# A change to a kernel

A Trainium2 kernel in Tile for eight cores. Each change is traced through the code before it is run; then its result is given, and at the end why.

## The inputs

From the reference program:

~~~python
D_MODEL = 1024
BATCH = 1
SEQ = 1024
DEPTH = 1
GRID_W = 64
CTX_LEN = 256
N_HEADS = 8
N_KV_HEADS = 2
HEAD_DIM = 128
Q_GROUP = N_HEADS // N_KV_HEADS
ATTN_WIDTH = N_HEADS * HEAD_DIM
KV_WIDTH = N_KV_HEADS * HEAD_DIM
ROPE_AXIS_DIM = HEAD_DIM // 2
ROPE_THETA = 10000.0
Q_BLOCK = 128
D_HYENA = D_MODEL // 2
HYENA_ORDER = 2
FILTER_EMB_DIM = 33
FILTER_HIDDEN = 64
FILTER_INNER = 2
DECAY_TARGET = 1e-2
FAST_DECAY_PCT = 0.3
SLOW_DECAY_PCT = 1.5
N_BRANCHES = 2
D_FF = 2816
CONV_W = 3
RMS_EPS = 1e-6
PROJ_WIDTH = ATTN_WIDTH + 2 * KV_WIDTH + (HYENA_ORDER + 1) * D_HYENA + N_BRANCHES * D_MODEL
N_MOD = 6
kernel_name = 'hybrid_gqa_hyena_convffn_prefix_dit'
_first_inputs = setup_float32
~~~

The reference program's inputs, by name, type and shape, before any split over the cores:

~~~text
x: bfloat16 [1, 1024, 1024]
c: bfloat16 [1, 1024]
ctx: bfloat16 [1, 256, 1024]
c_ctx: bfloat16 [1024]
w_mod: bfloat16 [1, 1024, 6144]
b_mod: bfloat16 [1, 6144]
norm1_w: bfloat16 [1, 1024]
norm2_w: bfloat16 [1, 1024]
w_in: bfloat16 [1, 1024, 5120]
b_in: bfloat16 [1, 5120]
q_norm_w: bfloat16 [1, 128]
k_norm_w: bfloat16 [1, 128]
hy_conv_w: bfloat16 [1, 3, 1536]
hy_conv_b: bfloat16 [1, 1536]
filt_w1: bfloat16 [1, 33, 64]
filt_b1: bfloat16 [1, 64]
filt_w_inner: bfloat16 [1, 2, 64, 64]
filt_b_inner: bfloat16 [1, 2, 64]
filt_freq: bfloat16 [1, 64]
filt_w_out: bfloat16 [1, 64, 2048]
hy_skip: bfloat16 [1, 2, 512]
w_attn_out: bfloat16 [1, 1024, 1024]
w_hy_out: bfloat16 [1, 512, 1024]
w_o: bfloat16 [1, 1024, 1024]
b_o: bfloat16 [1, 1024]
w_up: bfloat16 [1, 1024, 5632]
b_up: bfloat16 [1, 5632]
ffn_conv_w: bfloat16 [1, 3, 5632]
ffn_conv_b: bfloat16 [1, 5632]
w_down: bfloat16 [1, 2816, 1024]
b_down: bfloat16 [1, 1024]
final_norm_w: bfloat16 [1024]
~~~

## The kernel

This version passes the check below. Parts that the changes do not touch are left out, as marked.

~~~python
import math
from contextlib import ExitStack
import numpy as np
import ml_dtypes
import concourse.bass as bass
from concourse import mybir
from concourse.kernels.custom_comms.operand import DstId, remote_transfer
from concourse.libnrt import PhysicalAddress, get_dma_mask_from_physical, logical_to_physical_core_id
from concourse.kernels.custom_comms.mesh import tile_mesh_allgather_device, tile_mesh_alltoall_device
AF = mybir.ActivationFunctionType
OP = mybir.AluOpType
AX = mybir.AxisListType
BF = mybir.dt.bfloat16
F32 = mybir.dt.float32
ET = mybir.EngineType
G8 = [list(range(8))]
# ... lines 17 to 65 left out
def kernel(tc, ins, outs):
    nc = tc.nc
    V, S, T, P = nc.vector, nc.scalar, nc.tensor, nc.gpsimd
# ... lines 69 to 72 left out
    sb = es.enter_context(tc.sbuf_pool(name="sb", bufs=1))
# ... lines 74 to 80 left out
    ld = nc.sync.dma_start
# ... lines 82 to 90 left out
    es.enter_context(tc.manual_schedule(engines={ET.PE, ET.Activation, ET.DVE, ET.Pool, ET.SP}))
# ... lines 92 to 95 left out
    mhalf = sb.tile([128, 8], F32, name="mhalf")
    V.memset(mhalf[:], -0.5)
    warm = sb.tile([128, 1], F32, name="warm")
    crow = sb.tile([2, 128], BF, name="crow")
    ld(out=crow[0:1], in_=ins["c"][0:1, :])
    P.dma_start(out=crow[1:2], in_=ins["c_ctx"][:].unsqueeze(0))
# ... lines 102 to 111 left out
    P.dma_start(out=fw1b[0:33, 0], in_=ins["filt_w1"][0])
    P.dma_start(out=fw1b[:, 1:3], in_=ins["filt_w_inner"][0].rearrange("j a b -> a j b"))
    P.dma_start(out=prh[0:1, 0:64], in_=ins["filt_freq"][0:1])
    P.dma_start(out=prh[1:2, 0:64], in_=ins["filt_b1"][0:1])
    P.dma_start(out=prh[2:4, 0:64], in_=ins["filt_b_inner"][0])
    zT = mid.tile([33, 1024], F32, name="zT", tag="h8")
    P.dma_start(out=zT[:], in_=K["z"][:])
    S.activation(out=warm[:], in_=mhalf[:, 0:1], func=AF.Tanh)
    xb = sb.tile([128, 1024], BF, name="xb")
    ld(out=xb[:], in_=ins["x"][0])
    cxb = mid.tile([32, 1024], BF, name="cxb", tag="b2", bufs=4)
    ld(out=cxb[:], in_=ins["ctx"][0])
    prow = sb.tile([64, 128], BF, name="prow")
    ld(out=prow[0:8], in_=ins["norm1_w"][0].rearrange("(k p) -> k p", p=128))
    ld(out=prow[8:16], in_=ins["norm2_w"][0].rearrange("(k p) -> k p", p=128))
    ld(out=prow[16:64], in_=ins["b_mod"][0].rearrange("(k p) -> k p", p=128))
    wkv = sb.tile([128, 8, 512], BF, name="wkv", tag="W10")
    for k in range(0, 8, 2):
        ld(out=wkv[:, k:k + 2], in_=ins["w_in"][0, 128 * k:128 * k + 256, 1024:1536].rearrange("(k p) c -> p k c", p=128))
    rope = mid.tile([128, 2, 128], F32, name="rope", tag="rope")
    ld(out=rope[:], in_=K["rope"][bass.ds(pid * 128, 128)])
    wn = mid.tile([128, 2, 128], BF, name="wn")
    ld(out=wn[:, 1], in_=ins["k_norm_w"][0:1].to_broadcast([128, 128]))
    ld(out=wn[:, 0], in_=ins["q_norm_w"][0:1].to_broadcast([128, 128]))
    brow = sb.tile([10, 512], BF, name="brow")
    ld(out=brow[0:10], in_=ins["b_in"][0].rearrange("(r c) -> r c", c=512))
    wq = sb.tile([128, 8, 1024], BF, name="wq", tag="B16")
# ... lines 139 to 150 left out
    sc_ = "j (s c) -> j s c"
    ld(out=prl[0:1].rearrange(sc_, s=2), in_=bin_h[0:2, ch].unsqueeze(0))
    ld(out=prl[2:5].rearrange(sc_, s=2), in_=cw_h[:, 0:2, ch])
    ld(out=prl[8:9].rearrange(sc_, s=2), in_=cb_h[0:2, ch].unsqueeze(0))
    ld(out=prl[1:2, 0:64], in_=bin_h[2:3, ch])
    ld(out=prl[5:8, 0:64], in_=cw_h[:, 2, ch])
    ld(out=prl[9:10, 0:64], in_=cb_h[2:3, ch])
    wout = mid.tile([64, 4, 64], BF, name="wout")
    ld(out=wout[:], in_=ins["filt_w_out"][0].rearrange("a (q c) -> a q c", q=4)[:, :, ch])
    dec = mid.tile([128, 8, 2, 64], BF, name="dec", tag="dec")
    ld(out=dec[:], in_=K["dec"][bass.ds(pid, 1)].rearrange("o p a b c -> (o p) a b c"))
    rot = mid.tile([128, 4, 2, 4], F32, name="rot")
    ld(out=rot[:], in_=K["rot"][:])
    skip = mid.tile([128, 2, 64], BF, name="skip")
    for o in range(2):
        ld(out=skip[:, o], in_=ins["hy_skip"][0, o:o + 1, ch].to_broadcast([128, 64]))
# ... lines 167 to 172 left out
        ld(out=wmod2[:, 512 * j:512 * j + 512], in_=ins["w_mod"][0, :, 2048 + 512 * j:2560 + 512 * j])
# ... lines 174 to 180 left out
    ld(out=perm[:], in_=K["perm"][bass.ds(pid, 1)].rearrange("o p a b -> (o p) a b"))
# ... lines 182 to 184 left out
    ld(out=frow[0:6], in_=ins["ffn_conv_w"][0].rearrange("j (a c) -> (j a) c", a=2)[:, fsl])
    ld(out=frow[6:8], in_=ins["ffn_conv_b"][0].rearrange("(a c) -> a c", a=2)[:, fsl])
    ld(out=frow[8:10], in_=ins["b_up"][0].rearrange("(a c) -> a c", a=2)[:, fsl])
    def bias_mm(dst, r, n, start, idt=ident, kr=10):
        T.matmul(dst, idt[0:kr, r:r + 1].to_broadcast([kr, n]), brow[0:kr, :], start=start, stop=not start)
    def rstd(dst, ss, n, inv):
        p = ss.shape[0]
        V.tensor_scalar(out=dst, in0=ss, scalar1=inv, scalar2=1e-6, op0=OP.mult, op1=OP.add)
        P.tensor_tensor(out=dst, in0=dst, in1=mhalf[0:p, 0:n], op=OP.pow)
    hp = []
    for g in range(2):
        hp.append(mid.tile([128, 1026], F32, name=f"hp{g}", tag=f"hp{g}"))
        P.memset(hp[g][:, 0:1], 0.0)
        P.memset(hp[g][:, 1025:1026], 0.0)
# ... lines 199 to 205 left out
    S.activation(out=cth[:, 0:2], in_=cps[:, 0:2], func=AF.Tanh, scale=0.5)
    S.activation(out=warm[:], in_=mhalf[:, 0:1], func=AF.Sin)
    V.tensor_scalar(out=cth[:, 2:4], in0=cth[:, 0:2], scalar1=0.5, scalar2=0.5, op0=OP.mult, op1=OP.add)
    cT = sb.tile([128, 2], BF, name="cT")
    V.tensor_tensor(out=cT[:], in0=cps[:, 0:2], in1=cth[:, 2:4], op=OP.mult)
# ... lines 211 to 216 left out
    V.tensor_copy(out=msb[:], in_=mps[:, 0:32])
# ... lines 218 to 221 left out
        V.tensor_copy(out=fw1[0:33, 0], in_=fw1b[0:33, 0])
        V.tensor_copy(out=fw1[:, 1:3], in_=fw1b[:, 1:3])
        php = mmt("php", BF, [128, 1024])
        T.transpose(php[:, 0:4], prh, ident[0:4, 0:4])
        V.tensor_copy(out=hcol[:, 0:4], in_=php[:, 0:4])
        V.tensor_scalar(out=fsc[:, 0:1], in0=hcol[0:64, 0:1], scalar1=1.0 / (2 * math.pi), scalar2=None, op0=OP.mult)
        V.tensor_tensor(out=fsc[:, 1:4], in0=hcol[0:64, 1:4], in1=fsc[:, 0:1].to_broadcast([64, 3]), op=OP.mult)
# ... lines 229 to 233 left out
    def mlp_mm(l):
        kk = 33 if l == 0 else 64
        cur = mlp["x"]
        mlp["ps"] = [mmt(f"fps{l}{n}") for n in range(2)]
        for n in range(2):
            T.matmul(mlp["ps"][n][0:64, :], fw1[0:kk, l], cur[0:kk, 512 * n:512 * n + 512], start=True, stop=True)
    def mlp_act(l):
        mlp["y"] = [mid.tile([64, 512], F32, name=f"fy{l}{n}", tag="fy", bufs=2) for n in range(2)]
        for n in range(2):
            S.activation(out=mlp["y"][n][:], in_=mlp["ps"][n][0:64, :], func=AF.Identity, scale=fsc[:, 0:1], bias=fsc[:, 1 + l:2 + l])
    def mlp_red(l, n):
        y = mlp["y"][n]
        y2 = mid.tile([64, 512], F32, name=f"fz{l}{n}", tag="fz", bufs=1)
        V.tensor_scalar(out=y2[:], in0=y[:], scalar1=MAGIC, scalar2=MAGIC, op0=OP.add, op1=OP.subtract)
        V.tensor_tensor(out=y[:], in0=y[:], in1=y2[:], op=OP.subtract)
    def mlp_sin(l, n):
# ... lines 250 to 252 left out
        dst = nxt[0:64, 512 * n:512 * n + 512] if l < 2 else hid[:, 514 * n:514 * n + 512]
        S.activation(out=dst, in_=mlp["y"][n][:], func=AF.Sin, scale=6.283185)
# ... lines 255 to 258 left out
    st = sb.tile([128, 8], F32, name="st")
# ... lines 260 to 262 left out
    with tc.collective(replica_groups=G8, shared_outs=[mall[:]], sems=1) as cc:
        cc.remote_dma_broadcast_einops(mall[:], msb[:], remote_sem=cc.sems[0], repeat="R p f -> S p R f")
        S.activation(out=xn[:], in_=xb[:], func=AF.Square, accum_out=st[:, 0:1])
        S.activation(out=cxn[:], in_=cxb[:], func=AF.Square, accum_out=st[0:32, 1:2])
        rstd(st[:, 2:3], st[:, 0:1], 1, 1.0 / 1024)
        rstd(st[0:32, 3:4], st[0:32, 1:2], 1, 1.0 / 1024)
        pcp = mmt("pcp", BF, [128, 1024])
        T.transpose(pcp[:, 0:64], prow[:], ident[0:64, 0:64])
        V.tensor_copy(out=col[:], in_=pcp[:, 0:64])
        V.tensor_scalar(out=xn[:], in0=xb[:], scalar1=st[:, 2:3], scalar2=None, op0=OP.mult)
        V.tensor_scalar(out=cxn[:], in0=cxb[:], scalar1=st[0:32, 3:4], scalar2=None, op0=OP.mult)
# ... lines 274 to 281 left out
        cc.wait_inc(cc.sems[0], 16, acquire=[mall[:]])
# ... lines 283 to 286 left out
    V.reduce_sum(out=mv[:].rearrange("p j k b -> p (j k b)"), in_=mall[:].rearrange("p r f -> p f r"), axis=AX.X)
    V.tensor_tensor(out=mvf, in0=mvf, in1=col[:, 16:32].unsqueeze(2).to_broadcast([128, 16, 2]), op=OP.add)
    A1 = sb.tile([128, 8, 2], F32, name="A1")
    V.scalar_tensor_tensor(out=A1[:], in0=mv[:, 1], scalar=1.0, in1=col[:, 0:8].unsqueeze(2).to_broadcast([128, 8, 2]), op0=OP.add, op1=OP.mult)
    for k in range(4):
        S.activation(out=hTx[1][:, k, :], in_=xtp[1][:, k, :], func=AF.Identity, scale=A1[:, 4 + k, 0:1], bias=mv[:, 0, 4 + k, 0:1])
        V.tensor_scalar(out=hTx[0][:, k, :], in0=xtp[0][:, k, :], scalar1=A1[:, k, 0:1], scalar2=mv[:, 0, k, 0:1], op0=OP.mult, op1=OP.add)
    htmp = mid.tile([128, 8, 32], F32, name="htmp", tag="fz", bufs=1)
    V.tensor_tensor(out=htmp[:], in0=ctp[:, :, 0:32], in1=A1[:, :, 1:2].to_broadcast([128, 8, 32]), op=OP.mult)
    V.tensor_tensor(out=hTc[:], in0=htmp[:], in1=mv[:, 0, :, 1:2].to_broadcast([128, 8, 32]), op=OP.add)
# ... lines 297 to 302 left out
        V.scalar_tensor_tensor(out=TB[:, i, 0], in0=rope[:, 0], scalar=sc, in1=wn[:, i], op0=OP.mult, op1=OP.mult)
# ... lines 304 to 308 left out
    def rope_mul(src, nh, i, t):
        w = nh * 128
        t1, t2 = t[:, 0:w], t[:, 512:512 + w]
        V.tensor_tensor(out=t1.rearrange("p (h d) -> p h d", d=128), in0=src.rearrange("p (h d) -> p h d", d=128),
                        in1=TB[:, i, 0:1, :].to_broadcast([128, nh, 128]), op=OP.mult)
        s4 = src.rearrange("p (h a b) -> p h a b", h=nh, b=2)
# ... lines 315 to 319 left out
    def head_ss(src, dst, nh, p):
        for h in range(nh):
            junk = mid.tile([128, 128], BF, name=f"jk{nxt_i()}", tag="jk", bufs=1)
            S.activation(out=junk[0:p, :], in_=src[:, 128 * h:128 * h + 128], func=AF.Square, accum_out=dst[:, h:h + 1])
# ... lines 324 to 331 left out
    with tc.collective(replica_groups=G8, shared_outs=[hTall[0][:], hTall[1][:], kva[:]], sems=2) as cc:
        cc.remote_dma_broadcast_einops(hTall[0][:], hTx[0][:].rearrange("p k t -> p (k t)"), remote_sem=cc.sems[0], repeat="R p f -> S p R f")
        cc.remote_dma_broadcast_einops(hTall[1][:], hTx[1][:].rearrange("p k t -> p (k t)"), remote_sem=cc.sems[0], repeat="R p f -> S p R f")
# ... lines 335 to 354 left out
        S.activation(out=kvown[:, 256:512], in_=kvps[:, 256:512], func=AF.Copy)
        V.tensor_tensor(out=t1, in0=t1, in1=t2, op=OP.add)
# ... lines 357 to 360 left out
        S.activation(out=kcn[:, 256:512], in_=kvcps[0:32, 256:512], func=AF.Copy)
        V.tensor_tensor(out=kn[:].rearrange("p (h d) -> p h d", d=128), in0=t1.rearrange("p (h d) -> p h d", d=128),
                        in1=kss[:, 2:4].unsqueeze(2).to_broadcast([128, 2, 128]), op=OP.mult)
        rstd(kcst[:, 2:4], kcst[:, 0:2], 2, 1.0 / 128)
        V.tensor_tensor(out=kcq[:].rearrange("p (h d) -> p h d", d=128), in0=kvcps[0:32, 0:256].rearrange("p (h d) -> p h d", d=128),
                        in1=wn[0:32, 1:2, :].to_broadcast([32, 2, 128]), op=OP.mult)
        V.tensor_tensor(out=kcn[:, 0:256].rearrange("p (h d) -> p h d", d=128), in0=kcq[:].rearrange("p (h d) -> p h d", d=128),
                        in1=kcst[:, 2:4].unsqueeze(2).to_broadcast([32, 2, 128]), op=OP.mult)
# ... lines 369 to 374 left out
        V.tensor_copy(out=kvown[:, 0:256], in_=ktp[:, 0:256])
        V.tensor_copy(out=kvown[:, 512:640], in_=ktp[:, 256:384])
        cc.remote_dma_broadcast_einops(kva[:], kvown[:], remote_sem=cc.sems[1], repeat="R p f -> S p R f")
# ... lines 378 to 383 left out
        def q_copy(n):
            S.activation(out=qsb[:, 512 * n:512 * n + 512], in_=qps[n][:], func=AF.Copy)
        qpend = {}
        def q_post(n, part):
            sl = slice(512 * n, 512 * n + 512)
            if part == 0:
                qpend[n] = rope_mul(qsb[:, sl], 4, 0, tq)
            else:
                t1, t2 = qpend[n]
                V.tensor_tensor(out=qn[:, sl], in0=t1, in1=t2, op=OP.add)
# ... lines 394 to 397 left out
        def q_T(n):
# ... lines 399 to 401 left out
            S.activation(out=qT[:, 512 * n:512 * n + 512], in_=qtp[:, 0:512], func=AF.Copy)
# ... lines 403 to 417 left out
        S.activation(out=warm[:], in_=mhalf[:, 0:1], func=AF.Exp)
        cc.wait_inc(cc.sems[1], 16, acquire=[kva[:]])
        cc.wait_inc(cc.sems[0], 32, acquire=[hTall[0][:], hTall[1][:]])
    kcT = mid.tile([128, 2, 2, 256], BF, name="kcT", tag="kcT")
    V.tensor_copy(out=kcT[:].rearrange("p a b (r t) -> p (a b) r t", r=8),
                  in_=kva[:, :, 512:640].rearrange("p r (q t) -> p q r t", q=4))
# ... lines 424 to 426 left out
    def cols(o, s):
        c0 = o + 256 * (s % 2) + (s % 4) // 2
        return slice(c0, c0 + 255, 2)
# ... lines 430 to 439 left out
    def taps_post(t2):
# ... lines 441 to 447 left out
        P.tensor_tensor(out=hs[:, 0, 2 * t2:2 * t2 + 2], in0=a_, in1=b_, op=OP.add)
        V.tensor_tensor(out=hs[:, 1, 2 * t2:2 * t2 + 2], in0=a_, in1=b_, op=OP.subtract)
    skf = mid.tile([128, 128], F32, name="skf")
    fbx = {}
    def mk_fb():
        FB = fbx["FB"] = mid.tile([128, 4, 8, 128], BF, name="FB", tag="F8")
        P.tensor_tensor(out=FB[:, :, 0], in0=hs[:, 0, 0:4], in1=hs[:, 0, 4:8], op=OP.add)
        V.tensor_tensor(out=FB[:, :, 1], in0=hs[:, 1, 0:4], in1=hs[:, 1, 4:8], op=OP.add)
        V.tensor_tensor(out=FB[:, :, 2], in0=hs[:, 0, 0:4], in1=hs[:, 0, 4:8], op=OP.subtract)
        V.tensor_tensor(out=FB[:, :, 3], in0=hs[:, 1, 0:4], in1=hs[:, 1, 4:8], op=OP.subtract)
        V.tensor_scalar(out=skf[:], in0=skip[:].rearrange("p o c -> p (o c)"), scalar1=1.0 / (2 * L), scalar2=None, op0=OP.mult)
        V.tensor_scalar(out=FB[:, :, 4:8], in0=FB[:, :, 0:4], scalar1=-1.0, scalar2=None, op0=OP.mult)
# ... lines 460 to 466 left out
    def filt(ph):
# ... lines 468 to 478 left out
        for lh in range(2):
            m1 = mid.tile([128, 128], F32, name=f"m1_{ph}{lh}", tag="m1", bufs=4)
            S.activation(out=m1[:], in_=kps[:, 256 * lh:256 * lh + 128], func=AF.Copy, scale=rot[:, ph, lh, 2:3])
            m1s.append(m1)
        pend["filt", ph] = kps, m1s
    def filt_post(ph):
        kps, m1s = pend["filt", ph]
        m2s = []
        for lh in range(2):
            m2 = mid.tile([128, 128], F32, name=f"m2_{ph}{lh}", tag="m2", bufs=2)
            m2s.append(m2)
            V.scalar_tensor_tensor(out=m2[:], in0=kps[:, 256 * lh:256 * lh + 128], scalar=rot[:, ph, lh, 0:1], in1=skf[:], op0=OP.mult, op1=OP.add)
        for i, ms in ((0, m2s), (1, m1s)):
            for lh in range(2):
                V.scalar_tensor_tensor(out=Kt[:, i, ph, lh], in0=kps[:, 256 * lh + 128:256 * lh + 256], scalar=rot[:, ph, lh, 1 + 2 * i:2 + 2 * i], in1=ms[lh][:], op0=OP.mult, op1=OP.add)
    uT = mid.tile([128, 8, 192], BF, name="uT")
    hu, htm = {}, {}
    def stream_mm(g, h):
# ... lines 497 to 503 left out
        pend["st", g, h] = hps
# ... lines 505 to 507 left out
    def stream_ev(g, h):
        o, n = ((0, 128), (128, 64))[g]
        hps, p = pend["st", g, h], hu[g]
        S.activation(out=p[0:n, 1 + 512 * h:513 + 512 * h], in_=hps[0:n, :], func=AF.Identity, bias=hcol[0:n, 4 + g:5 + g])
        if h == 0:
            htm[g] = t4(f"hc{g}")
        P.tensor_scalar(out=htm[g][0:n, 512 * h:512 * h + 512], in0=p[0:n, 1 + 512 * h:513 + 512 * h], scalar1=hcol[0:n, 7 + 3 * g:8 + 3 * g],
                        scalar2=hcol[0:n, 12 + g:13 + g], op0=OP.mult, op1=OP.add)
    def stream_conv(g):
# ... lines 517 to 521 left out
        V.scalar_tensor_tensor(out=tmp[0:n, :], in0=p[0:n, 0:1024], scalar=w[0], in1=tmp[0:n, :], op0=OP.mult, op1=OP.add)
        V.scalar_tensor_tensor(out=u[0:n, 0:512], in0=p[0:n, 2:514], scalar=w[2], in1=tmp[0:n, 0:512], op0=OP.mult, op1=OP.add)
        V.scalar_tensor_tensor(out=u[0:n, 1023:511:-1], in0=p[0:n, 514:1026], scalar=w[2], in1=tmp[0:n, 512:1024], op0=OP.mult, op1=OP.add)
        hu[g] = u
    def stream_T(g):
# ... lines 527 to 531 left out
        S.activation(out=uT[:, :, o:o + n], in_=utp[:], func=AF.Copy)
    hy = {}
    def mkX(o):
        z = uT[:, :, 128:192] if o == 0 else hy["zn"][:]
        X = mid.tile([128, 4, 4, 64], BF, name=f"X{o}", tag="X", bufs=1)
        V.tensor_tensor(out=X[:, :, 0], in0=z[:, 0:4], in1=z[:, 4:8], op=OP.add)
        V.tensor_tensor(out=X[:, :, 2], in0=z[:, 0:4], in1=z[:, 4:8], op=OP.subtract)
        V.tensor_scalar(out=X[:, 2:4, 1], in0=X[:, 2:4, 2], scalar1=-1.0, scalar2=None, op0=OP.mult)
        V.tensor_scalar(out=X[:, 2:4, 3], in0=X[:, 2:4, 0], scalar1=-1.0, scalar2=None, op0=OP.mult)
# ... lines 541 to 555 left out
    def prod(o):
# ... lines 557 to 561 left out
        V.tensor_tensor(out=pr[:, 0], in0=a, in1=kc, op=OP.mult)
        V.tensor_tensor(out=pr[:, 1], in0=b, in1=ks, op=OP.mult)
        V.tensor_tensor(out=Y[:, 0, :, 1::-1, :], in0=pr[:, 0], in1=pr[:, 1], op=OP.add)
        V.tensor_tensor(out=pr[:, 2], in0=b, in1=kc, op=OP.mult)
        V.tensor_tensor(out=pr[:, 3], in0=a, in1=ks, op=OP.mult)
        V.tensor_tensor(out=Y[:, 1, :, 1::-1, :], in0=pr[:, 2], in1=pr[:, 3], op=OP.subtract)
        V.tensor_scalar(out=Y[:, :, :, 2], in0=Y[:, :, :, 0], scalar1=-1.0, scalar2=None, op0=OP.mult)
        hy["Y"] = Y
    def inv(o):
        Y = hy["Y"]
        yps = mmt(f"y{o}")
        for tau in range(4):
            for ph in range(4):
                for pm in range(2):
# ... lines 576 to 580 left out
                    T.matmul(yps[:, 128 * tau:128 * tau + 128], dft[:, pm, ph, 128 * tau:128 * tau + 128], pair(Y[:, pm, ph], i, j),
                             start=(ph == 0 and pm == 0), stop=(ph == 3 and pm == 1))
        yv = yps[:].rearrange("p (t e c) -> p t e c", t=4, e=2)
        db = hy["db"] = mid.tile([128, 4, 64], F32, name=f"db{o}", tag="rope")
        S.activation(out=db[:], in_=yv[:, :, 1], func=AF.Copy)
        hy["y"] = yps[:].rearrange("p (t e c) -> p t e c", t=4, e=2)
    def gate(o):
# ... lines 588 to 592 left out
        V.tensor_tensor(out=zn[:, 0:4], in0=y[:, :, 0], in1=db[:], op=OP.add)
        V.tensor_tensor(out=zn[:, 4:8], in0=y[:, :, 0], in1=db[:], op=OP.subtract)
# ... lines 595 to 607 left out
    def gatep(n):
# ... lines 609 to 614 left out
        S.activation(out=gt[0][:, 512 * n:512 * n + 512], in_=gps[:], func=AF.Tanh, scale=0.5)
# ... lines 616 to 629 left out
    def score_post(h):
# ... lines 631 to 635 left out
        S.activation(out=pe[:], in_=sc[:, 0:1280], func=AF.Exp, scale=rq[:, h:h + 1], bias=mx[:, 1:2], accum_out=mx[:, 2:3])
# ... lines 637 to 642 left out
    def ptrans(h):
# ... lines 644 to 646 left out
        for half in range(2):
# ... lines 648 to 651 left out
            S.activation(out=PT[:, 5 * half:5 * half + 5, :].rearrange("p a b -> p (a b)"), in_=ptp[:, 0:640], func=AF.Copy)
        ovs[h] = ptp[:, 768:1024].bitcast(F32)
    def pv(h):
# ... lines 655 to 660 left out
        S.activation(out=ob[:], in_=ovs[h], func=AF.Copy, scale=mx[:, 3:4])
    def o_T(h0, h1):
# ... lines 663 to 665 left out
        S.activation(out=oT[:, h0:h1].rearrange("p a b -> p (a b)"), in_=otp[:, 0:128 * (h1 - h0)], func=AF.Copy)
    def mod2_mm():
# ... lines 668 to 670 left out
        S.activation(out=msb2[:], in_=mps2[:, 0:32], func=AF.Copy)
# ... lines 672 to 680 left out
    woo = sb.tile([128, 8, 1024], BF, name="woo", tag="B16")
    fnw = sb.tile([128, 1024], BF, name="fnw")
    def ld_w1():
# ... lines 684 to 687 left out
        ld(out=fnw[:], in_=ins["final_norm_w"][:].unsqueeze(0).to_broadcast([128, 1024]))
# ... lines 689 to 692 left out
    def ffn_cols():
# ... lines 694 to 699 left out
        V.tensor_tensor(out=fcb[:], in0=fcol[:, :, 0:2], in1=fcol[:, :, 2:4], op=OP.add)
        V.tensor_tensor(out=fcb[:], in0=fcb[:], in1=fcol[:, :, 4:6], op=OP.add)
        V.tensor_tensor(out=fcb[:], in0=fcb[:], in1=fcol[:, :, 8:10], op=OP.mult)
        V.tensor_tensor(out=fcb[:], in0=fcb[:], in1=fcol[:, :, 6:8], op=OP.add)
# ... lines 704 to 715 left out
    def mk_grow(i, fac):
# ... lines 717 to 719 left out
        for n in range(2):
# ... lines 721 to 725 left out
            S.activation(out=grw[0][:, i, 512 * n:512 * n + 512], in_=gp[:], func=AF.Copy, scale=fac)
    def mul_wo(ks):
        for k in ks:
            P.tensor_tensor(out=woo[:, k], in0=woo[:, k], in1=grw[0][:, 0], op=OP.mult)
    def fold_x():
        t_ = t4("xpb")
        P.tensor_tensor(out=t_[:], in0=bob[:], in1=grw[0][:, 0], op=OP.mult)
        P.tensor_tensor(out=t_[:], in0=t_[:], in1=t_[:], op=OP.add)
        P.tensor_tensor(out=t_[:], in0=t_[:], in1=xb[:], op=OP.add)
        P.tensor_copy(out=xb[:], in_=t_[:])
        P.tensor_tensor(out=xl[:], in0=t_[:], in1=xb[:], op=OP.subtract)
    def fold_dn():
        for j in range(3):
            m = (128, 128, 96)[j]
            P.tensor_tensor(out=wdn[0:m, j], in0=wdn[0:m, j], in1=grw[0][0:m, 1], op=OP.mult)
        P.tensor_tensor(out=grw[0][:, 1], in0=grw[0][:, 1], in1=bob2[0][:], op=OP.mult)
# ... lines 742 to 745 left out
    def mod2_ag():
        tile_mesh_allgather_device(tc, mall2[:], msb2[:], "R p f -> S p R f", replica_groups=G8)
    def mod2_post():
        V.reduce_sum(out=mv2[:].rearrange("p j k -> p (j k)"), in_=mall2[:].rearrange("p r f -> p f r"), axis=AX.X)
        V.tensor_tensor(out=mv2[:].rearrange("p j k -> p (j k)"), in0=mv2[:].rearrange("p j k -> p (j k)"), in1=col[:, 32:64], op=OP.add)
        V.scalar_tensor_tensor(out=A2[:], in0=mv2[:, 2], scalar=1.0, in1=col[:, 8:16], op0=OP.add, op1=OP.mult)
# ... lines 752 to 761 left out
    def a2a_send():
        hya.append(mid.tile([128, 2, 8, 64], BF, name="hya", tag="why"))
        with tc.collective(replica_groups=G8, shared_outs=[hya[0][:]], sems=1) as cc:
            for par in range(2):
                cc.remote_dma_broadcast_einops(hya[0][:, par], hy["zs"][:, par], remote_sem=cc.sems[0], rearrange="R P S F -> S P R F")
            cc.wait_inc(cc.sems[0], 32, acquire=[hya[0][:]])
# ... lines 768 to 777 left out
    def hyena_cols():
        plp = mmt("plp", BF, [128, 1024])
        T.transpose(plp[:, 0:10], prl, ident[32:42, 32:42])
        S.activation(out=hcol[:, 4:14], in_=plp[:, 0:10], func=AF.Copy)
# ... lines 782 to 790 left out
    S.activation(out=vctx[:].rearrange("p a b c -> p (a b c)"), in_=vcp[:, 0:512], func=AF.Copy)
# ... lines 792 to 807 left out
        if h0 == 0:
            aop.extend(mmt(f"aop{n}") for n in range(2))
        for n in range(2):
            for h in range(h0, h1):
                T.matmul(aop[n][:], oT[:, h], wao[h // 4][:, h % 4, 512 * n:512 * n + 512], start=(h == 0), stop=(h == 7))
    hyx, mixh = {}, []
    def hyp_mm():
        hyx["ps"] = hyp = cur_ps[0].tile([128, 1536], F32, name="hyp", tag="sc", bufs=1)
        for q in range(4):
            for par in range(2):
                T.matmul(hyp[:, 128 * q:128 * q + 128], hya[0][:, par, 2 * q:2 * q + 2].rearrange("p a b -> p (a b)"), perm[:, par], start=(par == 0), stop=(par == 1))
        hyT = hyx["T"] = mid.tile([128, 4, 128], BF, name="hyT", tag="rope")
        V.tensor_copy(out=hyT[:].rearrange("p a b -> p (a b)"), in_=hyp[:, 0:512])
    def hop_mm(n):
        if n == 0:
            mixh.append(mid.tile([128, 1024], BF, name="mixh", tag="kcT"))
        hop = hyx["ps"][:, 512 + 512 * n:1024 + 512 * n]
        for q in range(4):
            T.matmul(hop, hyx["T"][:, q], who[0][:, q, 512 * n:512 * n + 512], start=(q == 0), stop=(q == 3))
    def hop_post():
        for n in range(2):
            V.scalar_tensor_tensor(out=mixh[0][:, 512 * n:512 * n + 512], in0=gt[0][:, 1024 + 512 * n:1536 + 512 * n], scalar=1.0,
                                   in1=hyx["ps"][:, 512 + 512 * n:1024 + 512 * n], op0=OP.add, op1=OP.mult)
    SLOT = [
        [[(stream, 1, 1)], [(taps, 2), (taps, 3), (taps_post, 2), (taps_post, 3), (q_post, 1, 1), (stream, 0, 0), mod2_mm, mod2_ag]],
        [[mk_fb, (q_T, 1), (stream, 0, 1)], [(filt, 0), (stream_conv, 1), (filt, 1)]],
        [[(filt_post, 0), (filt_post, 1), (filt, 2)], [(filt, 3), (filt_post, 2), (stream_T, 1), (mkX, 0), (filt_post, 3)]],
        [[(fwd, 0), (prod, 0)], [(gatep, 0), (gatep, 1), ld_w2, mod2_post, mk_hb, (mk_grow, 0, 0.5), fold_x, (mul_wo, range(8)), (stream_conv, 0)]],
        [[(inv, 0), (o_T, 0, 4), (stream_T, 0), (gate, 0), (mkX, 1)], [(gatep, 2)]],
        [[(fwd, 1), (prod, 1)], [(gatep, 3), ld_who, ld_ffn, ld_bd, (mk_grow, 1, 1.0)]],
        [[(inv, 1), (gate, 1), a2a_send], [(aop_mm, 0, 4), (o_T, 4, 7), ffn_cols]],
        [[(aop_mm, 4, 7)], [hyp_mm, fold_dn, (hop_mm, 0), (hop_mm, 1), hop_post]],
    ]
    for h in range(8):
        if h < 7:
            score_mm(h + 1)
        ptrans(h)
        if h == 0:
            stream_ev(1, 0)
        if h < 7:
            score_post(h + 1)
        else:
            recip(7)
        seq(*SLOT[h][0])
        pv(h)
        seq(*SLOT[h][1])
    o_T(7, 8)
    aop_mm(7, 8)
    mixb = mid.tile([128, 1024], BF, name="mixb", tag="b2", bufs=4)
    for n in range(2):
        sl = slice(512 * n, 512 * n + 512)
        V.scalar_tensor_tensor(out=mixb[:, sl], in0=gt[0][:, sl], scalar=1.0, in1=aop[n][:], op0=OP.add, op1=OP.mult)
    es_ps.close()
    es_ps = ExitStack()
    cur_ps[0], cur_ps[1] = es_ps.enter_context(tc.psum_pool(name="psC", bufs=1, reuse_waits="tile")), 8
    wop = [mmt(f"wop{n}") for n in range(2)]
    for n in range(2):
        sl = slice(512 * n, 512 * n + 512)
        T.matmul(wop[n][:], ident[:], xb[:, sl], start=True, stop=False)
        T.matmul(wop[n][:], ident[:], xl[:, sl], start=False, stop=False)
    mixT = mid.tile([128, 1024], BF, name="mixT", tag="b2", bufs=4)
    for n in range(2):
        mtp = mmt(f"mtp{n}")
        for k in range(4 * n, 4 * n + 4):
            for i, m_ in enumerate((mixh[0], mixb)):
                T.matmul(mtp[:, 128 * (k % 4):128 * (k % 4) + 128], m_[:, 128 * k:128 * k + 128], ident[:], start=(i == 0), stop=(i == 1))
        S.activation(out=mixT[:, 512 * n:512 * n + 512], in_=mtp[:, 0:512], func=AF.Copy)
    x2 = mid.tile([128, 1024], BF, name="x2", tag="b2", bufs=4)
    xnew = sb.tile([128, 1024], F32, name="xnew")
    def xnew_add(n):
        sl = slice(512 * n, 512 * n + 512)
        V.tensor_tensor(out=xnew[:, sl], in0=wop[n][:], in1=grw[0][:, 1, sl], op=OP.add)
    sqj = mid.tile([128, 512], BF, name="sqj", tag="X")
    for n in range(2):
        for k in range(4):
            T.matmul(wop[n][:], mixT[:, 128 * k:128 * k + 128], woo[:, k, 512 * n:512 * n + 512], start=False, stop=False)
    for n in range(2):
        sl = slice(512 * n, 512 * n + 512)
        for k in range(4, 8):
            T.matmul(wop[n][:], mixT[:, 128 * k:128 * k + 128], woo[:, k, sl], start=False, stop=(k == 7))
# ... lines 888 to 895 stand in the diff
            V.tensor_copy(out=x2[:, sl], in_=wop[n][:])
    jps = mmt("jps")
    def spin(n):
        for _ in range(n):
            T.matmul(jps[:], ident[:], xb[:, 0:512], start=True, stop=True)
    spin(6)
    dg = mid.tile([128, 128], BF, name="dg", tag="jk", bufs=1)
    V.tensor_scalar(out=dg[:], in0=ident[:], scalar1=st[:, 7:8], scalar2=None, op0=OP.mult)
    h2 = [sb.tile([128, 2, 128], BF, name=f"h2{i}") for i in range(4)]
    h2a = [sb.tile([128, 2, 8, 256], BF, name=f"h2a{i}", tag=f"D{i}") for i in range(2)]
    h2all = [h2a[i // 2][:, i % 2] for i in range(4)]
    xnew_add(1)
    with tc.collective(replica_groups=G8, shared_outs=h2all, sems=4) as cc:
        for n in range(2):
            x2p = mmt(f"x2p{n}", F32, [128, 4, 128])
            for k in range(4 * n, 4 * n + 4):
                T.matmul(x2p[:, k % 4], x2[:, 128 * k:128 * k + 128], dg[:], start=True, stop=True)
            for i in range(2 * n, 2 * n + 2):
                for k in range(2 * i, 2 * i + 2):
                    if n:
                        S.activation(out=h2[i][:, k % 2], in_=x2p[:, k % 4], func=AF.Identity, scale=A2[:, k:k + 1], bias=mv2[:, 1, k:k + 1])
                    else:
# ... lines 918 to 923 stand in the diff
    h2v = [h2all[k // 2].rearrange("p r (k t) -> p r k t", k=2)[:, :, k % 2] for k in range(8)]
    es_ps.close()
    fs = es.enter_context(tc.sbuf_pool(name="fs", bufs=1, reuse_waits="tile"))
    ps2 = es.enter_context(tc.psum_pool(name="ps2", bufs=1, reuse_waits="tile"))
    def pst(name):
        return ps2.tile([128, 512], F32, name=name, tag="up", bufs=8)
    MS = (128, 128, 96)
    acts = {}
    def up(j):
        m = MS[j]
        pss = [[pst(f"ups{j}{a}{h}") for h in range(2)] for a in range(2)]
        if j:
            order = [(a, k, h) for h in range(2) for a in range(2) for k in range(8)]
        else:
            order = [(a, k, h) for k0 in (0, 2) for a in range(2) for k in (k0, k0 + 1) for h in range(2)]
            order += [(a, k, h) for h in range(2) for a in range(2) for k in range(4, 8)]
        for a, k, h in order:
            T.matmul(pss[a][h][0:m, :], wup[a][:, k, 128 * j:128 * j + m], h2v[k][:, 4 * h:4 * h + 4], start=(k == 0), stop=(k == 7))
        return pss
    def conv(j, pss, mid_half=None):
        m = MS[j]
        us = fs.tile([128, 2, 1024], F32, name=f"fu{j}", tag="fu", bufs=2)
        sv = fs.tile([128, 2], F32, name=f"sv{j}")
        act = acts[j] = fs.tile([128, 1024], BF, name=f"act{j}")
        w = [[fcol[0:m, j, 2 * i + a:2 * i + a + 1] for a in range(2)] for i in range(3)]
        def tap(a, i, dst, src):
            V.scalar_tensor_tensor(out=us[0:m, a, dst], in0=src, scalar=w[i][a], in1=us[0:m, a, dst], op0=OP.mult, op1=OP.add)
        for h in range(2):
            o = 512 * h
            g0, g1 = (0, 511) if h == 0 else (511, 1024)
            for a in range(2):
                S.activation(out=us[0:m, a, o:o + 512], in_=pss[a][h][0:m, :], func=AF.Identity, scale=w[1][a], bias=fcb[0:m, j, a:a + 1])
            if h and mid_half:
                mid_half()
            for a in range(2):
                p = pss[a][h][0:m, :]
                tap(a, 0, slice(o + 1, o + 512), p[:, 0:511])
                if h == 0:
                    V.tensor_copy(out=sv[0:m, a:a + 1], in_=p[:, 511:512])
                else:
                    tap(a, 2, slice(511, 512), p[:, 0:1])
            for a in range(2):
                p = pss[a][h][0:m, :]
                tap(a, 2, slice(o, o + 511), p[:, 1:512])
                if h:
                    tap(a, 0, slice(512, 513), sv[0:m, a:a + 1])
                c = 1023 * h
                V.tensor_tensor(out=us[0:m, a, c:c + 1], in0=us[0:m, a, c:c + 1], in1=feb[0:m, j, a, h:h + 1], op=OP.add)
                if a == 0:
                    S.activation(out=us[0:m, 0, g0:g1], in_=us[0:m, 0, g0:g1], func=AF.Gelu_apprx_tanh)
            (V if j == 2 else P).tensor_tensor(out=act[0:m, g0:g1], in0=us[0:m, 0, g0:g1], in1=us[0:m, 1, g0:g1], op=OP.mult)
    dns = {}
    PC = ((0, 512), (512, 256), (768, 256))
    PC = ((0, 512), (512, 256), (768, 256))
    def down(n, i, js=(0, 1, 2)):
        c0, w = PC[n]
        g = 512 // w
        if js[0] == 0:
            dns[n, i] = pst(f"dn{n}{i}")[:].rearrange("p (g w) -> p g w", w=w)
        for e in range(g):
            t = g * i + e
            for j in js:
                T.matmul(dns[n, i][:, e], acts[j][0:MS[j], 128 * t:128 * t + 128], wdn[0:MS[j], j, c0:c0 + w], start=(j == 0), stop=(j == 2))
    snd = [fs.tile([128, 8, w], BF, name=f"snd{n}") for n, (c0, w) in enumerate(PC)]
    rcv = [fs.tile([128, 8, w], BF, name=f"rcv{n}") for n, (c0, w) in enumerate(PC)]
    def evac(n, i, act=None):
        g = 512 // PC[n][1]
        if i % 2 if act is None else act:
            S.activation(out=snd[n][:, g * i:g * i + g], in_=dns[n, i], func=AF.Copy)
        else:
            V.tensor_copy(out=snd[n][:, g * i:g * i + g], in_=dns[n, i])
    def early():
        for t in range(3):
            down(0, t)
            evac(0, t, True)
        for t in range(3, 8):
            down(0, t, (0, 1))
    conv(0, up(0))
    conv(1, up(1))
    conv(2, up(2), early)
    xh2 = fs.tile([128, 1024], BF, name="xh2")
# ... lines 1005 to 1012 stand in the diff
        yps.append(pst(f"yps{n}"))
        d = yps[n][:, 0:w]
        for i, t_ in enumerate((xh2, xl2)):
# ... lines 1016 to 1025 stand in the diff
            down(0, t, (2,))
            evac(0, t)
        send(0)
        for n in range(1, 3):
            for i in range(4):
# ... lines 1031 to 1069 stand in the diff
~~~

## The check

Each version is built for the chip and then run in the instruction-level simulator with its race detector on. The run must end, and the outputs must be finite and agree with the reference within bounds. A version can fail by a data race, a semaphore race, a deadlock, NaN or inf, wrong values, a read of memory that it has not written, or a refusal by the build. The simulator fills memory that was never written with NaN and refuses most reads of bytes that still belong to an earlier tile. Tile gives a tile its slot at its first write; tiles of one tag take their slots in the order in which the code first writes them, while other ready work may be reordered; a deadlock over slots is found when the kernel is built.

## Change 1, to the kernel above

~~~diff
--- before.py
+++ after.py
@@ -888,8 +888,8 @@
         S.activation(out=sqj[:], in_=wop[n][:], func=AF.Square, accum_out=st[:, 4 + n:5 + n])
         if n == 0:
             V.tensor_copy(out=x2[:, sl], in_=wop[n][:])
+            V.tensor_scalar(out=st[:, 6:7], in0=st[:, 4:5], scalar1=1.0 / 1024, scalar2=1e-6, op0=OP.mult, op1=OP.add)
             xnew_add(0)
-            V.tensor_scalar(out=st[:, 6:7], in0=st[:, 4:5], scalar1=1.0 / 1024, scalar2=1e-6, op0=OP.mult, op1=OP.add)
         else:
             V.tensor_scalar(out=st[:, 7:8], in0=st[:, 5:6], scalar1=1.0 / 1024, scalar2=st[:, 6:7], op0=OP.mult, op1=OP.add)
             P.tensor_tensor(out=st[:, 7:8], in0=st[:, 7:8], in1=mhalf[:, 0:1], op=OP.pow)
@@ -918,6 +918,8 @@
                         V.tensor_scalar(out=h2[i][:, k % 2], in0=x2p[:, k % 4], scalar1=A2[:, k:k + 1], scalar2=mv2[:, 1, k:k + 1], op0=OP.mult, op1=OP.add)
                 cc.remote_dma_broadcast_einops(h2all[i], h2[i][:].rearrange("p k t -> p (k t)"), remote_sem=cc.sems[i], repeat="R p f -> S p R f")
         spin(9)
+        oall = sb.tile([128, 8, 1026], BF, name="oall", tag="B16")
+        P.memset(oall[:], 0.0)
         for i in range(4):
             cc.wait_inc(cc.sems[i], 16, acquire=[h2all[i]])
     es_mid.close()
@@ -1005,8 +1007,6 @@
     xl2 = fs.tile([128, 1024], BF, name="xl2")
     P.tensor_copy(out=xh2[:], in_=xnew[:])
     P.tensor_tensor(out=xl2[:], in0=xnew[:], in1=xh2[:], op=OP.subtract)
-    oall = sb.tile([128, 8, 1024], BF, name="oall", tag="B16")
-    P.memset(oall[:], 0.0)
     yps = []
     def gather(n):
         c0, w = PC[n]
@@ -1016,10 +1016,11 @@
             T.matmul(d, ident[:], t_[:, c0:c0 + w], start=(i == 0), stop=False)
         for r in range(8):
             T.matmul(d, ident[:], rcv[n][:, r], start=False, stop=(r == 7))
-    yb = fs.tile([128, 1024], BF, name="yb")
-    z = fs.tile([128, 1024], F32, name="z")
+    yb = fs.tile([128, 1026], BF, name="yb")
+    yrs = yb[:, 1024:1026].bitcast(F32)
+    sqj2 = fs.tile([128, 512], BF, name="sqj2")
     s2 = fs.tile([128, 8], F32, name="s2")
-    with tc.collective(replica_groups=G8, shared_outs=[t_[:] for t_ in rcv], sems=3) as cc:
+    with tc.collective(replica_groups=G8, shared_outs=[t_[:] for t_ in rcv] + [oall[:]], sems=6) as cc:
         def send(n):
             cc.remote_dma_broadcast_einops(rcv[n][:], snd[n][:], remote_sem=cc.sems[n], rearrange="R P S F -> S P R F")
         for t in range(3, 8):
@@ -1031,39 +1032,49 @@
                 down(n, i)
                 evac(n, i)
             send(n)
+        def to_core0(n):
+            c0, w = PC[n]
+            sl = slice(c0, c0 + w + (2 if n == 2 else 0))
+            for arm in tc.SwitchCoreId([ET.Pool], n=256):
+                node = arm.node_id_4
+                rank = arm.logical % 8
+                ps = int(arm) % 128
+                phys = [logical_to_physical_core_id(arm.logical - rank + r, node, trn_type="TRN2") for r in range(8)]
+                masks = [get_dma_mask_from_physical(p, phys[0]) for p in phys]
+                assert phys[rank] == ps and all(p // 8 == ps // 8 for p in phys)
+                pa = PhysicalAddress.from_phys(phys[0])
+                if rank:
+                    cc.remote_dma_fused([remote_transfer(dst_ids=[DstId(rid=pa.rid, pnc=pa.pnc)], dma_engine_mask=masks[rank],
+                                                         remote_sem=cc.sems[3 + n].sem, src=yb[:, sl], dst=oall[:, rank, sl])])
+                elif n == 2:
+                    for i in range(3):
+                        cc.wait_inc(cc.sems[3 + i], sum(bin(m_).count("1") for m_ in masks[1:]), acquire=[oall[:]])
+        for n in range(3):
+            cc.wait_inc(cc.sems[n], 16, acquire=[rcv[n][:]])
         for n in range(3):
             c0, w = PC[n]
-            cc.wait_inc(cc.sems[n], 16, acquire=[rcv[n][:]])
             gather(n)
             d = yps[n][:, 0:w]
-            S.activation(out=yb[:, c0:c0 + w], in_=d, func=AF.Square, accum_out=s2[:, n:n + 1])
+            S.activation(out=sqj2[:, 0:w], in_=d, func=AF.Square, accum_out=s2[:, n:n + 1])
+            if n == 2:
+                V.tensor_scalar(out=s2[:, 4:5], in0=s2[:, 2:3], scalar1=1.0 / 1024, scalar2=s2[:, 3:4], op0=OP.mult, op1=OP.add)
+                P.tensor_tensor(out=yrs, in0=s2[:, 4:5], in1=mhalf[:, 0:1], op=OP.pow)
+            V.tensor_tensor(out=yb[:, c0:c0 + w], in0=d, in1=fnw[:, c0:c0 + w], op=OP.mult)
             if n == 1:
                 V.tensor_tensor(out=s2[:, 3:4], in0=s2[:, 0:1], in1=s2[:, 1:2], op=OP.add)
                 V.tensor_scalar(out=s2[:, 3:4], in0=s2[:, 3:4], scalar1=1.0 / 1024, scalar2=1e-6, op0=OP.mult, op1=OP.add)
-            if n < 2:
-                V.tensor_tensor(out=z[:, c0:c0 + w], in0=d, in1=fnw[:, c0:c0 + w], op=OP.mult)
-    V.tensor_scalar(out=s2[:, 4:5], in0=s2[:, 2:3], scalar1=1.0 / 1024, scalar2=s2[:, 3:4], op0=OP.mult, op1=OP.add)
-    P.tensor_tensor(out=s2[:, 5:6], in0=s2[:, 4:5], in1=mhalf[:, 0:1], op=OP.pow)
-    V.tensor_tensor(out=z[:, 768:1024], in0=yps[2][:, 0:256], in1=fnw[:, 768:1024], op=OP.mult)
-    S.activation(out=yb[:, 0:384], in_=z[:, 0:384], func=AF.Copy, scale=s2[:, 5:6])
-    V.tensor_scalar(out=yb[:, 384:1024], in0=z[:, 384:1024], scalar1=s2[:, 5:6], scalar2=None, op0=OP.mult)
-    ld(out=out[0, 0:128], in_=yb[:])
-    with tc.collective(replica_groups=G8, shared_outs=[oall[:]], sems=1) as cc:
-        for arm in tc.SwitchCoreId([ET.Pool], n=256):
-            node = arm.node_id_4
-            rank = arm.logical % 8
-            ps = int(arm) % 128
-            phys = [logical_to_physical_core_id(arm.logical - rank + r, node, trn_type="TRN2") for r in range(8)]
-            masks = [get_dma_mask_from_physical(p, phys[0]) for p in phys]
-            assert phys[rank] == ps and all(p // 8 == ps // 8 for p in phys)
-            pa = PhysicalAddress.from_phys(phys[0])
-            if rank:
-                cc.remote_dma_fused([remote_transfer(dst_ids=[DstId(rid=pa.rid, pnc=pa.pnc)], dma_engine_mask=masks[rank],
-                                                     remote_sem=cc.sems[0].sem, src=yb[:], dst=oall[:, rank])])
-            else:
-                cc.wait_entry_barrier(synchronizes=[oall[:]])
-                cc.wait_inc(cc.sems[0], sum(bin(m_).count("1") for m_ in masks[1:]), acquire=[oall[:]])
-    for r, e in ((1, 3), (3, 5), (5, 8)):
-        ld(out=out[0, 128 * r:128 * e].rearrange("(r p) d -> p r d", p=128), in_=oall[:, r:e])
+            to_core0(n)
+    yo = fs.tile([128, 8, 1024], BF, name="yo")
+    def scale(r, act):
+        src = yb if r == 0 else oall[:, r]
+        sc_ = src[:, 1024:1026].bitcast(F32)
+        if act:
+            S.activation(out=yo[:, r], in_=src[:, 0:1024], func=AF.Copy, scale=sc_)
+        else:
+            V.tensor_scalar(out=yo[:, r], in0=src[:, 0:1024], scalar1=sc_, scalar2=None, op0=OP.mult)
+    for r, e in ((0, 1), (1, 2), (2, 4), (4, 6), (6, 8)):
+        for i in range(r, e):
+            scale(i, i in (4, 6))
+        ld(out=out[0, 128 * r:128 * e].rearrange("(r p) d -> p r d", p=128), in_=yo[:, r:e])
     es_ps.close()
     es.close()
~~~

### Trace

1. Hunks in order.
 - Hunk 1 puts the `st[:, 6:7]` scalar op before `xnew_add(0)` on Vector.
 - Hunk 2 writes `oall` (pool sb, tag B16, now [128, 8, 1026] BF) and its Pool memset inside the h2 collective, after `spin(9)`.
 - Hunk 3 drops the old `oall`.
 - Hunk 4 widens `yb` to 1026, adds `yrs` and `sqj2`, drops `z`, and gives the last collective `oall` and 6 semaphores.
 - Hunk 5 adds `to_core0(n)`, hoists three waits, sends unnormalised columns with the row factor behind them, drops the second collective and its `wait_entry_barrier`, and scales on the receiver into `yo`.

2. Hunk 1. `xnew_add(0)` writes `xnew[:, 0:512]` from `wop[0]` and `grw`. The moved op reads `st[:, 4:5]`, which the Square above it writes through `accum_out`, and writes `st[:, 6:7]`. They share no bytes. The reader, `scalar2=st[:, 6:7]` in the n == 1 branch, still comes after. Closed.

3. Hunk 2, slot. Is B16 free when the memset runs? Its tiles are first written in the order `wq`, `woo`, `oall`. The last readers of `woo` are the `wop` matmuls with k from 4 to 7, stop at k == 7. All of these precede `spin(6)`. The memset is a Pool instruction that waits for PE work already issued ahead of it. That PE work needs `mixT` and `woo`, whose Pool writes (`mul_wo`) lie far earlier. In code order the four h2 broadcasts come before the memset, and the four `wait_inc` calls come after it. No cycle forms, even if all of them sit on Pool's queue.

4. Size of that slot: 8 * 1026 * 2 = 16416 bytes, against 16384 for `woo`. The tag takes the larger size, so sb grows by 32 bytes. In fs, `z` (4096) goes, while `yb` gains 4, `sqj2` adds 1024 and `yo` adds 16384, for a net 13316 bytes. The printed fs tiles come to about 16384 (`fu`) + 6144 (`act`) + 4096 (`xh2`, `xl2`) + 16384 (`snd`) + 16384 (`rcv`) + 2052 + 1024 + 16384, near 79 KB, opened after `es_mid.close()`. The full sb total and the size of mid are in left-out lines, so the sum cannot be formed.

5. Does any remote write reach core 0's `oall` before its memset? The memset now runs before the last collective is entered. That collective lists `+ [oall[:]]` in `shared_outs`. Every core, core 0 included, issues `send(0)`, `send(1)` and `send(2)` before `to_core0`, so each core meets the entry handshake outside the arms. The old explicit barrier existed because rank 0 sent nothing in its own collective; here rank 0 sends three times. The listing in `shared_outs` puts core 0's memset before its readiness. The body of the handshake is not printed; its use for `rcv` and `h2all` has the same form, and the new ordering rests on that listing.

6. Semaphores. Indices 0 to 2 belong to `rcv`, and `cc.sems[3 + n]` gives 3, 4 and 5. The count of 6 fits. For n = 0, ranks 1 to 7 each send one transfer to core 0 with semaphore 3 and `masks[rank]`. For n = 1 it is semaphore 4, for n = 2 semaphore 5. Core 0 waits on each for the bit count of `masks[1:]`, one increment per participating engine from seven senders. Could a late column block meet an earlier block's wait? No, since each block has its own semaphore, which is what the Trainium skill's DMA page asks for: one semaphore per in-flight slot. Full counts on all three precede the acquire of `oall`.

7. The hoisted waits. `cc.wait_inc(cc.sems[n], 16, ...)` for n = 0, 1, 2 now run before any gather. All sends to `rcv` are issued before them on every core, and they depend on `snd` only, not on a gather. The arms begin after them. A core waiting for semaphore 2 waits for the others' third send, which needs nothing from this core that comes after its waits. No cycle.

8. The loop by hand.
 - n = 0: Square of `d` goes into `sqj2[:, 0:512]` with sum `s2[:, 0:1]`; Vector writes `yb[:, 0:512]`; the arm sends `sl` = 0:512.
 - n = 1: Square over 256 columns gives `s2[:, 1:2]`; Vector writes `yb[:, 512:768]`, then `s2[:, 3:4]` = (s0 + s1) / 1024 + 1e-6; it sends 512:768.
 - n = 2: `s2[:, 4:5]` uses `s2[:, 2:3]` and `s2[:, 3:4]`, both written; Pool raises it to -0.5 into `yrs`; Vector writes 768:1024; `sl` = 768 to 768 + 256 + 2 = 1026.

 The blocks tile 0:1026 exactly, and `yrs` is written before the arm that reads it. Later Vector writes hit columns outside those a pending transfer reads. `sqj2` is rewritten only by Scalar. Scalar and Vector both read `yps[n]`; that same-bank pair is serialised by bank tracking.

9. Operand rules. `yrs` starts at byte 2048 of its row. `oall[:, r]` puts the factor at 2052 * r + 2048: for r = 1, 4100; for r = 7, 16412. All are multiples of 4, which the SBUF page's start alignment rule demands for fp32. The [128, 1] F32 scalars are legal for a Vector `tensor_scalar` and as an activation scale. Pool reads `s2` and `mhalf` and writes SBUF, no PSUM. `fnw` is written by `ld_w1`; its call is in lines left out, but the replaced code read it at the same place.

10. Unwritten bytes on the receiver? On cores 1 to 7 the memset covers all 1026 columns, so `scale` multiplies 0 by 0 and gives finite zeros, as the old direct copy of zeros did. On core 0, rows 1 to 7 are filled by three blocks each, including columns 1024:1026. Row 0 comes from local `yb`, with `yrs` local. `yo` is written for i = 0; 1; 2, 3; 4, 5; 6, 7 just before each load out of the matching slice, and 4 and 6 go to Scalar. Complete.

11. Are the readers of `oall` ordered after arrival? On core 0 the third pass of the arm holds the three waits, with `acquire=[oall[:]]`. The Scalar and Vector reads come after that switch and depend on the acquire. The arms for n = 0 and 1 on rank 0 are empty; whether an empty arm is refused cannot be read here, though nothing printed requires a body.

12. Values. Old: y * w * r in fp32, rounded once to BF. New: y * w rounded to BF, then times r, rounded again. r itself crosses as four raw bytes, undisturbed by plain copies. One extra BF rounding, about 0.2 to 0.4 percent per element, is small beside the existing BF stages; the bound is not printed.

13. Weighing. No certain fault emerged. The riskiest new access is the remote write into `oall[:, rank, sl]` with the explicit barrier gone; `shared_outs=[t_[:] for t_ in rcv] + [oall[:]]`, together with the three sends on every core, closes it. Residual risks are the empty arms, 13 KB more in fs, and the handshake's unseen body. The forecast is a pass.

Verdict before the run: it passes the check (chance of passing: 77 in 100).

### Result

The version produced NaN or inf.

~~~text
concourse.bass_interp.WorkerFailure: Worker process crashed during simulation: 2 (exit code 1), 3 (exit code 1), 8 (exit code 1)
Worker 2 raised bass_rust.NonfiniteError: yb_1946 has 1 nan elements, 0.0030281007751937986%
(The other workers' errors are in this exception's `raised`, and on stderr.)
~~~

## Trying a fix

The message names `yb` with 1 NaN in 0.0030281 percent of the elements checked: 1 in 33024, or 128 * 258. That is `yb[:, 768:1026]`, the source of `to_core0(2)`. The line `yrs = yb[:, 1024:1026].bitcast(F32)` puts an fp32 factor there, while the transfer reads two BF elements. The factor's low 16 bits are arbitrary mantissa bits; about one pattern in 128 has BF's all-ones exponent and a nonzero mantissa, so a finite factor reads as NaN. With 128 rows, roughly one hit per core is expected. A repair must make every transferred element finite in the dtype of the transfer's operand, yet keep the factor's precision. Splitting it into a rounded BF value and a BF remainder does so without retyping a remote operand. `scale` must then add the two on both source paths, local and received.

~~~diff
--- before.py
+++ after.py
@@ -1018,5 +1018,5 @@
             T.matmul(d, ident[:], rcv[n][:, r], start=False, stop=(r == 7))
     yb = fs.tile([128, 1026], BF, name="yb")
-    yrs = yb[:, 1024:1026].bitcast(F32)
+    rs = fs.tile([128, 8], F32, name="rs")
     sqj2 = fs.tile([128, 512], BF, name="sqj2")
     s2 = fs.tile([128, 8], F32, name="s2")
@@ -1059,6 +1059,9 @@
             if n == 2:
                 V.tensor_scalar(out=s2[:, 4:5], in0=s2[:, 2:3], scalar1=1.0 / 1024, scalar2=s2[:, 3:4], op0=OP.mult, op1=OP.add)
-                P.tensor_tensor(out=yrs, in0=s2[:, 4:5], in1=mhalf[:, 0:1], op=OP.pow)
+                P.tensor_tensor(out=s2[:, 5:6], in0=s2[:, 4:5], in1=mhalf[:, 0:1], op=OP.pow)
             V.tensor_tensor(out=yb[:, c0:c0 + w], in0=d, in1=fnw[:, c0:c0 + w], op=OP.mult)
+            if n == 2:
+                V.tensor_copy(out=yb[:, 1024:1025], in_=s2[:, 5:6])
+                V.tensor_tensor(out=yb[:, 1025:1026], in0=s2[:, 5:6], in1=yb[:, 1024:1025], op=OP.subtract)
             if n == 1:
                 V.tensor_tensor(out=s2[:, 3:4], in0=s2[:, 0:1], in1=s2[:, 1:2], op=OP.add)
@@ -1068,5 +1071,6 @@
     def scale(r, act):
         src = yb if r == 0 else oall[:, r]
-        sc_ = src[:, 1024:1026].bitcast(F32)
+        sc_ = rs[:, r:r + 1]
+        V.tensor_tensor(out=sc_, in0=src[:, 1024:1025], in1=src[:, 1025:1026], op=OP.add)
         if act:
             S.activation(out=yo[:, r], in_=src[:, 0:1024], func=AF.Copy, scale=sc_)
~~~

Both carried columns are now ordinary finite BF values, written before the third transfer, and their fp32 sum restores the factor to about 16 bits. The block is still 258 columns wide and the counts are unchanged; `rs` adds 32 bytes per partition. Scalar's rows 4 and 6 wait for Vector's sums, without a cycle. The first run stopped before any core finished, so a hidden fault on core 0's arrival or in the final bounds remains possible. Chance of passing: 85 in 100.

The patched version passed the check.

The run confirms that the third send and everything after it, bounds included, pass with BF head and remainder; no chip was used. The patch removes the elements that read as NaN. It quiets the simulator's check and mends no value that a chip would get wrong, since the receiver read the same four bytes back as fp32. It gives up the factor's exact fp32 bits, and adds two Vector writes before the send and one Vector sum per row before the scaling.

"about one pattern in 128" is false: it is 127 in 32768, about one in 258, so 128 rows give about 0.5 hits, not "roughly one hit per core". "stopped before any core finished" is not shown: the message names three crashed workers.

## Why change 1 failed

The deciding rule follows from the message and from the repair: the elements a transfer reads are tested for finiteness by the dtype of the operand, not by the type in which their bytes were written. In the earlier kernel the source `src=yb[:]` held only finished bf16 outputs, with no factor packed behind them.

On a chip only the checker objects: the Trainium skill's DMA page calls the default operation a memcpy, and no dtype changes here.

The trace in hindsight. Step 12 went wrong: "r itself crosses as four raw bytes, undisturbed by plain copies". That is true of the bytes, but it assumed that nothing looks at them as bf16. Step 10 tested the receiver's rows for unwritten bytes, never the low half of the factor for its value as bf16.

Step 7 treated `cc.wait_inc` as a wait that runs in place. By default it only declares a count, and later accesses of the `acquire` buffers wait; moving the three calls ahead holds no core, so step 7's conclusion stands for another reason. The byte counts of `oall` in step 4 and the offsets in step 9 recount correctly. Step 13 named the remote write as the riskiest access, but weighed only its ordering and never the dtype of its source.

To carry over. When a change packs fp32 bits into a bf16 tile and sends the tile under its bf16 type, check whether either 16-bit half can read as NaN or inf, since this simulator tests transferred elements by dtype even though the bytes arrive intact.
